# A change to a kernel

A Trainium2 kernel in raw Bass for eight cores. Each change is traced through the code before it is run; then its result is given, and at the end why.

## The inputs

From the reference program:

~~~python
D_MODEL = 2048
BATCH = 4
SEQ = 2048
DEPTH = 1
D_MIX = D_MODEL
D_RET = D_MIX // 2
D_S5 = D_MIX - D_RET
RET_HEADS = 4
RET_HEAD_DIM = D_RET // RET_HEADS
RET_CHUNK = 128
S5_GROUP = 16
S5_GROUPS = D_S5 // S5_GROUP
S5_STATE = 64
S5_DT_MIN = 0.001
S5_DT_MAX = 0.1
D_FF = -(-8 * D_MODEL // (3 * 256)) * 256
N_PROJ = 4 * D_RET + D_S5
ROPE_BASE = 10000.0
EPS = 1e-6
def setup_inputs(seed: int = 0) -> dict:
    key = jax.random.key(seed)
    ks = jax.random.split(key, 24)
    f32 = jnp.float32
    def nrm(k, shape, scale):
        return jax.random.normal(k, shape, f32) * scale
    n_idx = jnp.arange(S5_STATE, dtype=f32)
    x = nrm(ks[0], (BATCH, SEQ, D_MODEL), 1.0)
    c = nrm(ks[1], (BATCH, D_MODEL), 1.0)
    w_ada = nrm(ks[2], (DEPTH, D_MODEL, 6 * D_MODEL), D_MODEL ** -0.5)
    b_ada = nrm(ks[3], (DEPTH, 6 * D_MODEL), 0.01)
    norm1_w = 1.0 + nrm(ks[4], (DEPTH, D_MODEL), 0.02)
    w_in = nrm(ks[5], (DEPTH, D_MODEL, N_PROJ), D_MODEL ** -0.5)
    ret_norm_w = 1.0 + nrm(ks[6], (DEPTH, D_RET), 0.02)
    s5_a_re = -0.5 + nrm(ks[7], (DEPTH, S5_GROUPS, S5_STATE), 0.01)
    s5_a_im = math.pi * n_idx + nrm(ks[8], (DEPTH, S5_GROUPS, S5_STATE), 0.01)
    s5_log_step = jax.random.uniform(ks[9], (DEPTH, S5_GROUPS), f32,
                                     math.log(S5_DT_MIN), math.log(S5_DT_MAX))
    s5_b_re = nrm(ks[10], (DEPTH, S5_GROUPS, S5_STATE, S5_GROUP), (2 * S5_GROUP) ** -0.5)
    s5_b_im = nrm(ks[11], (DEPTH, S5_GROUPS, S5_STATE, S5_GROUP), (2 * S5_GROUP) ** -0.5)
    s5_c_re = nrm(ks[12], (DEPTH, S5_GROUPS, S5_GROUP, S5_STATE), 0.5)
    s5_c_im = nrm(ks[13], (DEPTH, S5_GROUPS, S5_GROUP, S5_STATE), 0.5)
    s5_d = nrm(ks[14], (DEPTH, S5_GROUPS, S5_GROUP), 1.0)
    w_glu = nrm(ks[15], (DEPTH, D_S5, D_S5), D_S5 ** -0.5)
    b_glu = nrm(ks[16], (DEPTH, D_S5), 0.01)
    w_out = nrm(ks[17], (DEPTH, D_MIX, D_MODEL), D_MIX ** -0.5)
    norm2_w = 1.0 + nrm(ks[18], (DEPTH, D_MODEL), 0.02)
    w_gate_up = nrm(ks[19], (DEPTH, D_MODEL, 2 * D_FF), D_MODEL ** -0.5)
    w_down = nrm(ks[20], (DEPTH, D_FF, D_MODEL), D_FF ** -0.5)
    final_norm_w = 1.0 + nrm(ks[21], (D_MODEL,), 0.02)
    return {'x': x, 'c': c, 'w_ada': w_ada, 'b_ada': b_ada, 'norm1_w': norm1_w,
            'w_in': w_in, 'ret_norm_w': ret_norm_w,
            's5_a_re': s5_a_re, 's5_a_im': s5_a_im, 's5_log_step': s5_log_step,
            's5_b_re': s5_b_re, 's5_b_im': s5_b_im, 's5_c_re': s5_c_re, 's5_c_im': s5_c_im,
            's5_d': s5_d, 'w_glu': w_glu, 'b_glu': b_glu, 'w_out': w_out,
            'norm2_w': norm2_w, 'w_gate_up': w_gate_up, 'w_down': w_down,
            'final_norm_w': final_norm_w}
~~~

## The kernel

This version passes the check below. Parts that the changes do not touch are left out, as marked.

~~~python
import collections
import numpy as np
import concourse.bass as bass
import concourse.mybir as mybir
from concourse.bass_utils import run_bass_kernel_spmd
F32 = mybir.dt.float32
BF16 = mybir.dt.bfloat16
AF = mybir.ActivationFunctionType
ALU = mybir.AluOpType
AX = mybir.AxisListType
D = 2048
NT = 1024
# ... lines 13 to 27 left out
def declare(nc):
    d = Names()
    def din(name, shape):
        return nc.dram_tensor(name, list(shape), F32, kind="ExternalInput").ap()
    d.xm = din("xm", [NT, D]); d.xp = din("xp", [NP, D])
    d.tab = din("tab", [128, 360])
    d.w_ada = din("w_ada", [24, 128, 8192]); d.b_ada = din("b_ada", [1, 6 * D]); d.fnw = din("fnw", [1, D])
    d.w_u = din("w_u", [2, 128, 8192]); d.w_kv = din("w_kv", [4, 128, 8192])
    d.w_qk = din("w_qk", [4, 128, 8192]); d.w_vg = din("w_vg", [4, 128, 8192])
    d.lam = din("lam", [128, 640]); d.bc = din("bc", [128, 2048])
# ... lines 38 to 40 left out
    d.ident = din("ident", [128, 128])
# ... lines 42 to 45 left out
    d.out = nc.dram_tensor("out", [NT, D], F32, kind="ExternalOutput").ap()
    d.w1s = nc.dram_tensor("w1s", [8, 128, 1024], BF16, kind="Internal").ap()
    d.cls = nc.dram_tensor("cls", [8, 128, 2, 4, 144], BF16, kind="Internal").ap()
    d.ks = nc.dram_tensor("ks", [8, 16, 8, 128], BF16, kind="Internal").ap()
    return d
class Map:
    def __init__(self, nc, base):
        self.nc, self.at = nc, base
    def __call__(self, name, shape, dt=F32):
        n = int(np.prod(shape[1:])) * (2 if dt == BF16 else 4)
        off = self.at
        self.at = off + -(-n // 32) * 32
        assert self.at <= 229344, (name, self.at)
        return self.nc.alloc_sbuf_tensor_at(name, list(shape), dt, offset=off)
def place(nc):
    t = Names()
    m = Map(nc, 16512)
    t.identb = m("identb", [128, 128], BF16)
# ... lines 64 to 66 left out
    fixb = m.at
    t.tab = m("tab_sb", [128, 360])
    t.tri = t.tab[:, 0:128]; t.pmask = t.tab[:, 128:136]
    t.n1w = t.tab[:, 136:152]; t.n2w = t.tab[:, 152:168]; t.badaT = t.tab[:, 168:264]; t.rnw = t.tab[:, 264:272]; t.bglu = t.tab[:, 272:280]
    t.kscale = t.tab[:, 280:312]; t.vdecay = t.tab[:, 312:344]; t.cT = t.tab[:, 344:360]
# ... lines 72 to 76 left out
    t.crep_at = m.at
    t.crep = m("crep", [128, 16, 128], BF16)
    zone = m.at
    t.hp = m("hp", [128, 16, NP], BF16); t.hm = m("hm", [128, 16, NT], BF16)
    ring = m.at
    t.ring = [m(f"ring{i}", [128, 8192], BF16) for i in range(3)]
    x = m.at
    t.utok = m("utok", [128, 2, 32, 128], BF16)
    t.w1 = [m(f"w1_{i}", [128, 4, 2, 128], BF16) for i in range(2)]
    t.cl = [m(f"cl_{i}", [128, 2, 4, 128], BF16) for i in range(2)]
    t.T = [m(f"T_{i}", [128, 8, 128], BF16) for i in range(2)]
    y = m.at
    m = Map(nc, x)
    t.xs = [m(f"xs{i}", [128, D]) for i in range(2)]; t.xn = [m(f"xn{i}", [128, D], BF16) for i in range(2)]
    t.junk = m("junk", [128, D], BF16)
    assert m.at <= y
    m = Map(nc, y)
    t.lam = m("s5_lam", [128, 640])
    t.Are, t.Aim, t.dtt = t.lam[:, 0:32], t.lam[:, 32:64], t.lam[:, 64:96]
    t.E = t.lam[:, 96:640].rearrange("p (a b) -> p a b", b=32)
    t.ar, t.ph, t.cre, t.cim, t.tA, t.tB, t.tC, t.tD = [m("s5_" + n, [128, 32]) for n in "ar ph cre cim tA tB tC tD".split()]
    vb = m.at
    t.eA, t.eF, t.mag, t.PWre, t.PWim = [m("s5_" + n, [128, 17, 32]) for n in "eA eF mag PWre PWim".split()]
    t.bc = m("s5_bc", [128, 2048])
# ... lines 101 to 116 stand in the diff
    t.vb = [m(f"vb{i}", [128, 4, 8, 16]) for i in range(2)]
    m = Map(nc, y)
    t.ustage = Map(nc, y + 8192)("ustage", [128, 32, 128], BF16)
    t.ssmg = m("ssmg", [128, 8, NT], BF16); t.stateb = m("stateb", [128, 4, 512], BF16)
    heads = m.at
    t.iota = m("iota_sb", [128, 256])
    t.cosp = m("cosp_sb", [128, 8, 128]); t.sinp = m("sinp_sb", [128, 8, 128])
    t.cosC = [m(f"cosC{i}", [128, 256]) for i in range(3)]; t.sinC = [m(f"sinC{i}", [128, 256]) for i in range(3)]
    t.frac = m("frac", [128, 256]); t.fabs = m("fabs", [128, 256]); t.prod = m("prod", [128, 256]); t.turn = m("turn", [128, 256])
    t.m1 = m("m1", [128, 2, 256]); t.m2 = m("m2", [128, 2, 256]); t.w = m("w_s5", [128, 2, 256]); t.r = m("r_s5", [128, 2, 256])
    t.m3 = m("m3", [128, 2, 128]); t.m4 = m("m4", [128, 2, 128])
    t.sp = [m(f"sprev{i}", [128, 2, 128], BF16) for i in range(2)]
    t.ub = [m(f"ub{i}", [128, 2, 256], BF16) for i in range(3)]
    t.ra = m("ra", [128, 2, 128]); t.rb = m("rb", [128, 2, 128])
    t.kp = [m(f"kp{i}", [128, 2, 128], BF16) for i in range(3)]; t.vp = [m(f"vp{i}", [128, 256], BF16) for i in range(3)]
    t.gy = m("gy", [128, 8, 8, 16], BF16)
    m = Map(nc, y)
    t.mixT = m("mixT", [128, 8, NT], BF16)
    m = Map(nc, heads)
    t.g1bc = m("g1bc", [128, D]); t.g2bc = m("g2bc", [128, D])
# ... lines 137 to 139 left out
    t.bst = m("bst", [128, 8, 6]); t.mv = m("mv", [128, 8, 2]); t.rsd = m("rsd", [128, 8])
    m = Map(nc, x)
# ... lines 142 to 144 left out
    assert m.at <= y
    m = Map(nc, zone)
# ... lines 147 to 150 left out
    assert m.at <= zone + 32768
    m = Map(nc, zone)
    t.xres = m("xres", [128, 8, D])
# ... lines 154 to 156 left out
def place_ffn(nc, t, fixb, ring, x, y, heads):
    wo = [ring + 16384 * (SLOT["WO", i] % 3) for i in range(3)]
    tail = Map(nc, heads + 16384)
    t.h2T = [tail(f"h2T{i}", [128, NT], BF16) for i in range(12)]
    crep = Map(nc, t.crep_at)
    t.h2T += [crep(f"h2T{i}", [128, NT], BF16) for i in range(12, 14)]
    m = Map(nc, wo[1])
# ... lines 164 to 166 left out
    m = Map(nc, wo[0])
    t.wgu += [m(f"wgu{i}", [128, 2, 16, 128], BF16) for i in range(1, 3)]
    m = Map(nc, wo[2])
    t.act = [m(f"act{i}", [128, NT], BF16) for i in range(8)]
    m = Map(nc, heads)
    t.act += [m(f"act{i}", [128, NT], BF16) for i in range(8, 12)]
    m = Map(nc, x + 16384)
    t.dw = [m(f"dw{i}", [128, 512]) for i in range(2)]
    t.xn2 = [m(f"xn2_{i}", [128, D], BF16) for i in range(2)]
    assert m.at <= y
    m = Map(nc, x + 18432)
    t.sgb = [m(f"sgb{i}", [128, 512], BF16) for i in range(2)]
    t.act += [m(f"act{i}", [128, NT], BF16) for i in range(12, 16)]
    m = Map(nc, y + 18432)
    t.act.append(m("act16", [128, NT], BF16))
    assert m.at <= heads
    m = Map(nc, fixb)
    t.act.append(m("act17", [128, NT], BF16))
    assert m.at <= t.crep_at
    wd = [Map(nc, x), Map(nc, y)]
    t.wd = [m(f"wd{i}", [128, 18, 512], BF16) for i, m in enumerate(wd)]
    wl = [Map(nc, x), Map(nc, y)]
    t.wl = [wl[i % 2](f"wl{i}", [128, 8, 512], BF16) for i in range(4)]
    m = Map(nc, heads + 16384)
    t.fnw = m("fnw_sb", [128, D]); t.ob = [m(f"ob{i}", [128, D]) for i in range(2)]
    m = Map(nc, y + 16384)
    t.junk2 = m("junk2", [128, D], BF16)
    m = Map(nc, t.crep_at)
    t.junkf = m("junkf", [128, D], BF16)
SEM_NAMES = (
    "d_tab d_identb d_lam d_bc d_Dd d_iota d_us d_rp d_fnw d_kq d_g1 d_g2 "
    "condb crep pe_ada ada vchain p_dve p_act n1_sq n1_sr n1_rs n1_xn n1_tr n1_h n1_hv modp modm moda "
    "cneg vbk bst pbk clb pe_prep prep tz "
    "pe_u u prod turn fr2 tab1 tab ub pe_trp pe_S m12 w scan m34 sprev gelu pe_y pe_ft ft "
    "pe_kv krot kp vp vdec pe_st st "
    "pe_qk rot rot_out pe_vg vg pe_sc scv sca pe_out gst gmv gsr grs yn rtok pe_rt mix "
    "pe_glu sgl ms "
    "pe_wo wm xo n2_sq n2_sr n2_rs n2_xn n2_tr n2_h n2_hv mod2 "
    "pe_gu sl act dmul pe_dn xd fsq fsr frs fob"
).split()
class Sems(collections.namedtuple("Sems", SEM_NAMES)):
    pass
def semaphores(nc):
# ... lines 210 to 216 stand in the diff
class Chain:
    def __init__(self, eng, sem):
        self.eng, self.sem, self.n = eng, sem, 0
    def __call__(self, ins):
        self.n += 1
        ins.then_inc(self.sem, 1)
    def sync(self):
        if self.n:
            self.eng.wait_ge(self.sem, self.n)
def consumed(s, q):
    kind, i = RING[q]
    if kind == "A":
        return s.pe_ada, i + 1
    if kind == "U":
        return s.pe_u, 16 * (i + 1)
    if kind == "KV":
        return s.pe_kv, 8 * (i + 1)
    if kind == "QK":
# ... lines 235 to 240 left out
def landed(e, s, kind, i):
    q = SLOT[kind, i]
    e.wait_ge(s.d_ring[q % 3], 16 * (q // 3 + 1))
# ... lines 244 to 256 left out
def proj_free(e, s, r):
    if r < 3:
        return
    kind, i = PROJ[r - 3]
    if kind == "U":
        e.wait_ge(s.u, i + 1)
    elif kind == "KV":
        e.wait_ge(s.vp, i + 1)
        e.wait_ge(s.krot, 2 * i + 2)
    elif kind == "QK":
        e.wait_ge(s.rot, 2 * i + 2)
    elif kind == "VG":
        e.wait_ge(s.vg, 2 * i + 2)
    elif kind == "GLU":
        e.wait_ge(s.sgl, i + 1)
    elif kind == "A":
        e.wait_ge(s.ada, i + 1)
    else:
        e.wait_ge(s.wm, i + 1)
def bank_bf(t, i):
    return t.b[i][:].bitcast(BF16)
# ... lines 278 to 288 stand in the diff
def normed_out(e, s, j):
    if j < 16:
        e.wait_ge(s.n1_h, j + 1)
    elif j % 2:
        e.wait_ge(s.n1_hv, (j - 16) // 2 + 1)
    else:
        e.wait_ge(s.n1_h, 16 + (j - 16) // 2 + 1)
def kv(*tiles):
    return [("KV", i) for i in tiles]
STEPS = (run("A", 8, 1) + kv(0, 1, 3, 4, 6, 7, 9, 10) + run("U", 16, 14),
         run("U", 31, 1) + kv(12, 13, 14, 16, 17, 18, 20, 21, 22, 24, 25, 26, 28, 29, 30, 31) + run("A", 12, 1) + run("QK", 0, 5))
STEP = {PLACE[tile]: (half, n - 1) for half, tiles in enumerate(STEPS) for n, tile in enumerate(tiles)}
def s5_slot(r):
    return STEP.get(r, (None, None))
LOADS = {("U", 15): (11, 12), ("KV", 7): (13, 14), ("U", 31): (16,), ("KV", 15): (15, 17), ("KV", 23): (19, 18), ("KV", 31): (20, 21)}
PIECES = [(b, 128 * b, min(512, 1024 - 128 * b)) for b in range(8)] + [(b, 128 * b + 512, 512 - 128 * b) for b in range(4)]
POFF = [sum(1024 - 128 * x for x in range(b)) for b in range(8)]
def ffn_tile(i):
    part = 0
    while i >= 4 * PARTS[part] + 32:
        i -= 4 * PARTS[part] + 32
        part += 1
    return part, i
def ffn_index(part, j):
    return sum(4 * n + 32 for n in PARTS[:part]) + j
def down_tile(part, q):
    return (q // 4, q % 4) if part == 2 else (q % 8, q // 8)
def strided(x):
# ... lines 317 to 328 stand in the diff
    for cc in range(8):
        store(cc)
    stored(e, s)
    def mats(cc):
        i = cc % 2
        if cc >= 2:
            e.wait_ge(s.pe_S, 4 * (cc - 1))
        else:
            e.wait_ge(s.tz, 2)
        e.dma_start(out=t.w1[i][:], in_=d.w1s[cc].rearrange("p (a r n) -> p a r n", a=4, r=2)).then_inc(s.d_w1[i], 16)
        if cc >= 2:
            e.wait_ge(s.pe_y, 4 * (cc - 1))
        e.dma_start(out=t.cl[i][:], in_=d.cls[cc, :, :, :, 0:128]).then_inc(s.d_ct[i], 16)
        for k in range(8):
            e.dma_start(out=t.T[i][16 * k:16 * k + 16, :, 0:(k + 1) * 16], in_=d.ks[cc, :, :, (7 - k) * 16:128]).then_inc(s.d_ct[i], 16)
    mats(0); mats(1)
    e.dma_start(out=t.iota[:], in_=d.iota[:]).then_inc(s.d_iota, 16)
    for x, y in ((t.cosp, d.cosp), (t.sinp, d.sinp)):
        e.dma_start(out=x[:].rearrange("p a b -> p (a b)"), in_=y[:]).then_inc(s.d_rp, 16)
    for cc in range(2, 8):
        if cc == 5:
            e.wait_ge(s.pe_trp, 16)
            e.wait_ge(s.u, 24)
            e.dma_start(out=t.utok[:, 0], in_=t.ustage[:]).then_inc(s.d_us, 16)
# ... lines 353 to 360 left out
    for x, y in ((t.cosk, d.cosk), (t.sink, d.sink)):
        e.dma_start(out=x[:], in_=y[:]).then_inc(s.d_kq, 16)
    e.wait_ge(s.ft, 16)
    for x, seg, sem in ((t.g1bc, 2, s.d_g1), (t.g2bc, 5, s.d_g2)):
        e.dma_start(out=x[:], in_=d.b_ada[0:1, seg * D:(seg + 1) * D].partition_broadcast(128)).then_inc(sem, 16)
# ... lines 366 to 368 left out
    for tt in (0, 1, 2, 4, 5, 6, 7, 3):
# ... lines 370 to 375 left out
        e.dma_start(out=t.xres[:, tt, :], in_=strided(d.xm)[tt]).then_inc(s.d_xres[tt], 16)
    e.wait_ge(s.pe_gu, 176)
    e.dma_start(out=t.fnw[:], in_=d.fnw[0:1, :].partition_broadcast(128)).then_inc(s.d_fnw, 16)
    for tt in range(8):
        e.wait_ge(s.fob, tt + 1)
        e.dma_start(out=strided(d.out)[tt], in_=t.ob[tt % 2][:]).then_inc(s.d_out[tt % 2], 16)
    for i in range(2):
        e.wait_ge(s.d_out[i], 64)
def pool_program(nc, d, t, s):
    e = nc.gpsimd
    src = {"A": d.w_ada, "U": d.w_u, "KV": d.w_kv, "QK": d.w_qk, "VG": d.w_vg, "WO": d.w_out}
    def load(q):
        if q >= 3:
            sem, n = consumed(s, q - 3)
            e.wait_ge(sem, n)
        kind, i = RING[q]
        if kind == "A":
            seg, cg = ADA[i]
            w = d.w_ada[seg * 4 + cg]
        else:
# ... lines 396 to 417 stand in the diff
    e.wait_ge(s.p_dve, P_PW)
    pb = Chain(e, s.pbk)
    def c_powers(cc):
        k = slice(4 * cc, 4 * cc + 4)
        def C(x):
            return x[:, k, :].unsqueeze(2).to_broadcast([128, 4, 9, 16])
# ... lines 424 to 454 stand in the diff
        tokens(i)
    load(9); load(10)
    e.wait_ge(s.n1_sq, 16)
    e.wait_ge(s.n1_tr, 32)
    for i in range(2):
        e.memset(t.T[i][:], 0.0).then_inc(s.tz, 1)
    def prefix_key(n):
        e.wait_ge(s.krot, 2 * n + 2)
        if n >= 3:
            e.wait_ge(s.pe_st, n - 2)
        e.tensor_tensor(t.kp[n % 3][:, 0, :], t.ra[:, 0, :], t.rb[:, 1, :], op=ALU.subtract).then_inc(s.kp, 1)
        e.tensor_tensor(t.kp[n % 3][:, 1, :], t.ra[:, 1, :], t.rb[:, 0, :], op=ALU.add).then_inc(s.kp, 1)
    def previous_states(k):
        e.wait_ge(s.m34, 2 * k + 2)
        if k >= 2:
            e.wait_ge(s.pe_y, k - 1)
        e.tensor_tensor(t.sp[k % 2][:, 0, :], t.m3[:, 0, :], t.m4[:, 1, :], op=ALU.subtract).then_inc(s.sprev, 1)
        e.tensor_tensor(t.sp[k % 2][:, 1, :], t.m3[:, 1, :], t.m4[:, 0, :], op=ALU.add).then_inc(s.sprev, 1)
    def whole_turns(k):
        if k == 0:
            e.wait_ge(s.d_iota, 16)
# ... lines 476 to 478 left out
    def rotated(k):
# ... lines 480 to 483 left out
        e.tensor_tensor(t.w[:, 1, :], t.m1[:, 1, :], t.m2[:, 0, :], op=ALU.subtract).then_inc(s.w, 1)
# ... lines 485 to 502 left out
    for r in range(MAIN):
# ... lines 504 to 508 left out
        for q in LOADS.get((kind, i), ()):
            load(q)
    def rotary(j):
# ... lines 512 to 519 left out
        e.tensor_tensor(dst[:, 0, c], t.rt[0][:], t.rt[2][:], op=ALU.subtract).then_inc(s.rot_out, 1)
# ... lines 521 to 537 left out
    while q <= SLOT["VG", 1]:
        load(q)
        q += 1
    for h in range(1, 4):
# ... lines 542 to 546 left out
        while q <= (None, SLOT["VG", 2], SLOT["VG", 3], SLOT["WO", 2])[h]:
            load(q)
            q += 1
    gate(3, 0); gate(3, 1)
    load(q)
# ... lines 552 to 580 left out
def pe_program(nc, d, t, s):
# ... lines 582 to 584 left out
    def ada(r, a):
        bank = r % 3 if a >= 8 else a % 2
        if a >= 8:
            proj_free(e, s, r)
        elif a >= 2:
            e.wait_ge(s.ada, a - 1)
        w = t.ring[landed(e, s, "A", a)]
        for kc in range(16):
            ins = e.matmul(t.b[bank][:], t.crep[:, kc, :], w[:, kc * 512:(kc + 1) * 512], start=(kc == 0), stop=(kc == 15))
        ins.then_inc(s.pe_ada, 1)
    def normed(i):
        e.wait_ge(s.n1_xn, i + 1)
        for half in range(2):
            j = 2 * i + half
            if j >= 3:
                normed_out(e, s, j - 3)
            for f in range(8):
                ins = e.transpose(bank_bf(t, XB[j % 3])[:, f * 128:(f + 1) * 128], t.xn[i % 2][:, (half * 8 + f) * 128:(half * 8 + f + 1) * 128], t.identb[:])
            ins.then_inc(s.n1_tr, 1)
    def s5_matrices(cc):
        def free(q):
            if q >= 2:
                e.wait_ge(s.prep, q - 1)
        e.wait_ge(s.bst, 2 * cc + 2)
        q = 3 * cc
        free(q)
# ... lines 611 to 617 stand in the diff
        for half in range(2):
            q = 3 * cc + 1 + half
            free(q)
            rows = slice(64 * half, 64 * half + 64)
# ... lines 622 to 650 stand in the diff
        cg, j = divmod(i, 16)
        blk, j = divmod(j, 8)
        w = t.ring[landed(e, s, "U", cg)] if j == 0 and blk == 0 else t.ring[SLOT["U", cg] % 3]
        x = t.hm if blk else t.hp
        proj_free(e, s, r)
        if r < 2:
            e.wait_ge(s.ada, 7 + r)
        for kc in range(16):
            if r == 0:
                e.wait_ge(s.modp, kc + 1)
            elif r == 8:
                if kc in MOD_ACT:
                    e.wait_ge(s.moda, MOD_ACT.index(kc) + 1)
                else:
                    e.wait_ge(s.modm, 17 + kc - len([f for f in MOD_ACT if f < kc]))
            ins = e.matmul(t.b[r % 3][:], x[:, kc, j::8] if blk else x[:, kc, j * 128:(j + 1) * 128], w[:, kc * 512:(kc + 1) * 512], start=(kc == 0), stop=(kc == 15))
        ins.then_inc(s.pe_u, 1)
    def kv_tile(r, n):
# ... lines 669 to 684 left out
    def u_blocks(k):
        if k % 16 == 0:
            e.wait_ge(s.u, 16 * (k // 16 + 1))
            if k:
                e.wait_ge(s.d_us, 16)
# ... lines 690 to 694 left out
        for g in range(2):
            for blk in range(2):
                ins = e.transpose(bank_bf(t, 4)[:, (2 * g + blk) * 128:(2 * g + blk + 1) * 128], t.utok[:, blk, l + g, :], t.identb[:])
        ins.then_inc(s.pe_trp, 1)
    def s_block(k):
        cc = k // 4
        if k % 4 == 0:
            e.wait_ge(s.d_w1[cc % 2], 16 * (cc // 2 + 1))
# ... lines 703 to 709 left out
    def outputs(k):
        cc = k // 4
        e.wait_ge(s.sprev, 2 * k + 2)
        if k % 4 == 0:
            e.wait_ge(s.d_ct[cc % 2], 144 * (cc // 2 + 1))
# ... lines 715 to 718 left out
        for g in range(2):
            rows = slice(64 * g, 64 * g + 64)
            o = t.b[(6, 3)[g]][:, (k % 4) * 128:(k % 4 + 1) * 128]
            e.matmul(o, t.ub[k % 3][:, g, 128:256], t.T[cc % 2][:, 2 * (k % 4) + g, :], start=True, stop=False)
            for r in range(2):
                ins = e.matmul(o, t.sp[k % 2][rows, r, :], t.cl[cc % 2][rows, r, k % 4, :], start=False, stop=(r == 1))
        ins.then_inc(s.pe_y, 1)
    def to_features(cc, half):
# ... lines 727 to 730 left out
        for i in range(4 * half, 4 * half + 4):
            ins = e.transpose(bank_bf(t, 4)[:, (4 + i % 4) * 128:(5 + i % 4) * 128], t.gy[:, 7 - i, :, :].rearrange("p g c -> p (g c)"), t.identb[:])
# ... lines 733 to 755 left out
    for r in range(MAIN):
# ... lines 757 to 764 left out
        else:
            ada(r, i)
        s5_after(r)
        if r < 8:
            normed(8 + r)
# ... lines 770 to 825 left out
    def ret_transpose(h, half):
# ... lines 827 to 829 left out
        for dc in range(2):
            for i in range(4):
                ins = e.transpose(bank_bf(t, 3)[:, (dc * 4 + i) * 128:(dc * 4 + i + 1) * 128], t.rtok[4 * half + i][:, dc * 128:(dc + 1) * 128], t.identb[:])
# ... lines 833 to 844 left out
    for h in range(4):
# ... lines 846 to 854 left out
        for a in ADA_QK[h]:
            ada(r, a)
# ... lines 857 to 866 left out
        for a in ADA_VG[h]:
            ada(r, a)
            r += 1
        if h == 0:
            glu(r)
            r += 16
            ada(r, 16)
# ... lines 874 to 881 left out
    def norm2_transpose(tt):
        e.wait_ge(s.n2_xn, tt + 1)
        for half in range(2):
# ... lines 885 to 887 left out
            for f in range(8):
                ins = e.transpose(bank_bf(t, 4 + j % 4)[:, f * 128:(f + 1) * 128], t.xn2[tt % 2][:, (half * 8 + f) * 128:(half * 8 + f + 1) * 128], t.identb[:])
# ... lines 890 to 949 left out
def act_program(nc, d, t, s):
    e = nc.scalar
    e.wait_ge(s.d_tab, 16)
    e.activation(t.condb[:], t.cT[:], AF.Silu).then_inc(s.condb, 1)
    def square(i):
        tokens_landed(e, s, i)
        if i:
            e.wait_ge(s.n1_sq, i)
        e.activation(t.junk[:], token_tile(t, i)[:], AF.Square, accum_out=t.ssq[:, i:i + 1]).then_inc(s.n1_sq, 1)
        e.wait_ge(s.n1_sq, i + 1)
        if i == 0:
            e.wait_ge(s.p_dve, 2)
        e.activation(t.rstd[:, i:i + 1], t.ssq[:, i:i + 1], AF.Sqrt, scale=1.0 / D, bias=t.eps[:, 0:1]).then_inc(s.n1_sr, 1)
    def normed(i):
        for half in range(2 if i < 8 else 1):
            j = 2 * i + half
            h, c = (t.hp, i * 128) if i < 8 else (t.hm, (i - 8) * 128)
            e.wait_ge(s.n1_tr, j + 1)
            if i == 8:
                stored(e, s)
            e.copy(h[:, half * 8:half * 8 + 8, c:c + 128], bank_bf(t, XB[j % 3]).rearrange("p (a b) -> p a b", a=8)).then_inc(s.n1_h, 1)
    def s5_matrices(cc):
        i = cc % 4
        if cc >= 4:
            e.wait_ge(s.d_st[i], 48)
        for k in range(3):
            q = 3 * cc + k
            e.wait_ge(s.pe_prep, q + 1)
            if k == 0:
                e.copy(t.w1o[i][:], bank_bf(t, 6 + q % 2)).then_inc(s.prep, 1)
            else:
                e.copy(t.ko[i][:, k - 1::2, :], t.b[6 + q % 2][0:16, :].rearrange("p (a b) -> p a b", a=4)).then_inc(s.prep, 1)
    e.wait_ge(s.d_lam, 16)
    e.activation(t.dtt[:], t.dtt[:], AF.Exp).then_inc(s.p_act, 1)
    e.wait_ge(s.p_dve, P_EA)
    e.activation(t.mag[:], t.eA[:], AF.Exp).then_inc(s.p_act, 1)
    e.wait_ge(s.p_dve, P_F)
    e.activation(t.PWim[:], t.eF[:], AF.Sin, scale=TWO_PI).then_inc(s.p_act, 1)
    e.activation(t.eA[:], t.eF[:], AF.Abs).then_inc(s.p_act, 1)
    e.wait_ge(s.p_act, 4)
# ... lines 990 to 1004 stand in the diff
    s5_matrices(7)
    square(8)
    def tables(k):
        i = k % 3
        if k >= 3:
            e.wait_ge(s.m34, 2 * k - 4)
        e.wait_ge(s.fr2, k + 1)
        e.activation(t.sinC[i][:], t.frac[:], AF.Sin, scale=-TWO_PI).then_inc(s.tab, 1)
        e.activation(t.fabs[:], t.frac[:], AF.Abs).then_inc(s.tab1, 1)
        e.wait_ge(s.tab1, k + 1)
        e.activation(t.cosC[i][:], t.fabs[:], AF.Sin, scale=-TWO_PI, bias=t.halfpi[:, 0:1]).then_inc(s.tab, 1)
    def turns(k):
        if k == 0:
            e.wait_ge(s.d_iota, 16)
        else:
            e.wait_ge(s.fr2, k)
        e.activation(t.prod[:], t.iota[:], AF.Copy, scale=t.ph8[:, k:k + 1]).then_inc(s.prod, 1)
    def u_tile(r, i):
# ... lines 1023 to 1044 left out
    def u_blocks(k):
# ... lines 1046 to 1048 left out
        e.copy(t.ub[k % 3][:], bank_bf(t, 4)[:, 0:512].rearrange("p (a b) -> p a b", a=2)).then_inc(s.ub, 1)
# ... lines 1050 to 1055 left out
    def to_features(cc, half):
        e.wait_ge(s.pe_ft, 2 * cc + half + 1)
        e.copy(t.ssmg[:, cc, half * 512:half * 512 + 512], bank_bf(t, 4)[:, 512:1024]).then_inc(s.ft, 1)
# ... lines 1059 to 1079 left out
    for r in range(MAIN):
# ... lines 1081 to 1084 left out
        if kind == "U":
            u_tile(r, i)
            if r < 8:
                if r < 7:
                    square(9 + r)
                normed(8 + r)
# ... lines 1091 to 1117 left out
    def mixed(h, half):
# ... lines 1119 to 1122 left out
        for dc in range(2):
            e.activation(t.mixT[:, 2 * h + dc, half * 512:half * 512 + 512], bank_bf(t, 3)[:, dc * 512:dc * 512 + 512], AF.Copy, scale=t.rnw[:, 2 * h + dc:2 * h + dc + 1]).then_inc(s.mix, 1)
# ... lines 1125 to 1155 left out
    def square2(tt):
# ... lines 1157 to 1161 left out
        e.activation(t.rstd2[:, tt:tt + 1], t.ssq2[:, tt:tt + 1], AF.Sqrt, scale=1.0 / D, bias=t.eps[:, 0:1]).then_inc(s.n2_sr, 1)
    def normed2(tt):
# ... lines 1164 to 1166 left out
        for f in range(8):
            e.activation(t.h2T[f][:, tt * 128:(tt + 1) * 128], bank_bf(t, 4 + 2 * tt % 4)[:, f * 128:(f + 1) * 128], AF.Identity,
# ... lines 1169 to 1181 left out
    for tt in range(8):
# ... lines 1183 to 1188 left out
        e.activation(t.rstdf[:, tt:tt + 1], q, AF.Sqrt, scale=1.0 / D, bias=t.eps[:, 0:1]).then_inc(s.fsr, 1)
P_EA, P_F, P_PW = 6, 12, 14
def dve_program(nc, d, t, s):
# ... lines 1192 to 1202 left out
    def magnitudes():
        e.wait_ge(s.d_lam, 16)
# ... lines 1205 to 1209 left out
        assert p.n == P_EA
    def turns():
        v(e.tensor_scalar(t.tB[:], t.ph[:], 8.0, None, op0=ALU.mult))
        v(e.tensor_scalar(t.tC[:], t.tB[:], ROUND, -ROUND, op0=ALU.add, op1=ALU.add))
        v(e.tensor_tensor(t.ph8[:], t.tB[:], t.tC[:], op=ALU.subtract))
# ... lines 1215 to 1217 left out
        v(e.tensor_tensor(t.eF[:], t.eF[:], t.eA[:], op=ALU.subtract))
        assert p.n == P_F
    def input_matrices():
# ... lines 1221 to 1223 left out
        assert p.n == P_PW
# ... lines 1225 to 1236 left out
        v(e.tensor_tensor(t.tC[:], t.tA[:], t.Aim[:], op=ALU.mult))
        v(e.tensor_tensor(t.cim[:], t.cim[:], t.tC[:], op=ALU.subtract))
        v(e.tensor_tensor(t.cim[:], t.cim[:], t.tD[:], op=ALU.mult))
        def bc(x):
            return x[:].unsqueeze(2).to_broadcast([128, 32, 16])
        e.wait_ge(s.d_bc, 16)
        v(e.tensor_tensor(t.bbre[:], t.Bre[:], bc(t.cre), op=ALU.mult))
        v(e.tensor_tensor(t.tE[:], t.Bim[:], bc(t.cim), op=ALU.mult))
        v(e.tensor_tensor(t.bbre[:], t.bbre[:], t.tE[:], op=ALU.subtract))
        v(e.tensor_tensor(t.bbim[:], t.Bim[:], bc(t.cre), op=ALU.mult))
        v(e.tensor_tensor(t.tE[:], t.Bre[:], bc(t.cim), op=ALU.mult))
        v(e.tensor_tensor(t.bbim[:], t.bbim[:], t.tE[:], op=ALU.add))
        e.wait_ge(s.d_tab, 16)
        e.tensor_scalar(t.vdecm[:], t.vdecay[:], t.pmask[:, 0:1], None, op0=ALU.mult).then_inc(s.vdec, 1)
    def b_powers(cc):
        k = slice(4 * cc, 4 * cc + 4)
        def B(x):
            return x[:, k, :].unsqueeze(2).to_broadcast([128, 4, 8, 16])
# ... lines 1255 to 1267 stand in the diff
        seg, cg = ADA[a]
        bank = t.b[PLACE["A", a] % 3 if a >= 8 else a % 2]
        c = slice(cg * 512, (cg + 1) * 512)
        f = slice(4 * cg, 4 * cg + 4)
        e.wait_ge(s.pe_ada, a + 1)
        if seg in (2, 5):
            g = t.g1bc if seg == 2 else t.g2bc
            e.wait_ge(s.d_g1 if seg == 2 else s.d_g2, 16)
            e.tensor_tensor(g[:, c], bank[:], g[:, c], op=ALU.add).then_inc(s.ada, 1)
            return
        vc.sync()
        if a > 8:
            e.wait_ge(s.mod2, a - 8)
        for i in range(4):
            ins = e.scalar_tensor_tensor(t.diag[:, i, :], bank[:, i * 128:(i + 1) * 128], 1.0, t.identb[:], op0=ALU.mult, op1=ALU.mult, accum_out=t.ared[:, i:i + 1])
        ins.then_inc(s.ada, 1)
        e.wait_ge(s.ada, a + 1)
        b = t.badaT[:, seg * 16 + 4 * cg:seg * 16 + 4 * cg + 4]
        if seg in (0, 3):
            out = t.sh1 if seg == 0 else t.sh2
            ins = e.tensor_tensor(out[:, f], t.ared[:], b, op=ALU.add)
        else:
            out, w = (t.a1, t.n1w) if seg == 1 else (t.a2, t.n2w)
            vc(e.scalar_tensor_tensor(t.ared2[:], t.ared[:], 1.0, b, op0=ALU.add, op1=ALU.add)); vc.sync()
            ins = e.tensor_tensor(out[:, f], t.ared2[:], w[:, f], op=ALU.mult)
        if seg in (0, 1):
            vc(ins); vc.sync()
        else:
            ins.then_inc(s.mod2, 1)
    def normed(i):
        q = t.rstd[:, i:i + 1]
        e.wait_ge(s.n1_sr, i + 1)
        e.reciprocal(q, q).then_inc(s.n1_rs, 1)
        e.wait_ge(s.n1_rs, i + 1)
        if i >= 2:
            e.wait_ge(s.n1_tr, 2 * i - 2)
        e.tensor_scalar(t.xn[i % 2][:], token_tile(t, i)[:], q, None, op0=ALU.mult).then_inc(s.n1_xn, 1)
    def modulate(h, fc, sem):
        e.tensor_scalar(h, h, t.a1[:, fc:fc + 1], t.sh1[:, fc:fc + 1], op0=ALU.mult, op1=ALU.add).then_inc(sem, 1)
    e.wait_ge(s.d_identb, 16)
    def second_half(i):
        c = (i - 8) * 128
        e.wait_ge(s.n1_tr, 2 * i + 2)
        if i == 8:
            stored(e, s)
        e.tensor_copy(t.hm[:, 8:16, c:c + 128], bank_bf(t, XB[(2 * i + 1) % 3]).rearrange("p (a b) -> p a b", a=8)).then_inc(s.n1_hv, 1)
    magnitudes()
# ... lines 1315 to 1336 stand in the diff
        normed(i)
        if i > 8:
            second_half(i - 1)
        if i == 12:
            normed_out(e, s, 22); normed_out(e, s, 23)
        if i >= 12:
            for fc in range(4 * i - 48, 4 * i - 44):
                modulate(t.hm[:, fc, 0:512], fc, s.modm)
    second_half(15)
    normed_out(e, s, 30); normed_out(e, s, 31)
    for fc in range(16):
        if fc not in MOD_ACT:
            modulate(t.hm[:, fc, 512:1024], fc, s.modm)
    def phases(k):
        if k:
            e.wait_ge(s.tab, 2 * k)
        e.wait_ge(s.turn, k + 1)
        e.wait_ge(s.prod, k + 1)
        e.scalar_tensor_tensor(t.frac[:], t.turn[:], ROUND, t.prod[:], op0=ALU.subtract, op1=ALU.subtract).then_inc(s.fr2, 1)
    def two(x, c=slice(0, 256)):
        return x[:, c].unsqueeze(1).to_broadcast([128, 2, c.stop - c.start])
    def rotate(k):
        S = t.b[5][:].rearrange("p (a b) -> p a b", a=2)
        e.wait_ge(s.pe_S, k + 1)
        e.wait_ge(s.tab, 2 * k + 2)
# ... lines 1362 to 1379 left out
    def prefix_key(r, n):
        k = t.b[r % 3][:, 0:256].rearrange("p (a b) -> p a b", a=2)
        e.wait_ge(s.pe_kv, n + 1)
        e.wait_ge(s.d_rp, 32)
# ... lines 1384 to 1404 left out
    for r in range(MAIN):
# ... lines 1406 to 1409 left out
        elif kind == "A":
            ada(i)
        s5_last(r)
    def qk_tile(r, j):
# ... lines 1414 to 1420 left out
        elif q == 4 and h == 0:
            e.wait_ge(s.d_kq, 32)
# ... lines 1423 to 1438 left out
    def group_norm(h, half):
        for g in (2 * half, 2 * half + 1):
# ... lines 1441 to 1444 left out
            for k in range(2):
                y = t.b[6 + (i // 2) % 2][:, k * 256:(k + 1) * 256]
                e.bn_stats(t.bst[:, 2 * g + k, :], y).then_inc(s.gst, 1)
            for k in range(2):
                e.wait_ge(s.gst, i + k + 1)
                e.bn_aggr(t.mv[:, 2 * g + k, :], t.bst[:, 2 * g + k, :]).then_inc(s.gmv, 1)
# ... lines 1451 to 1453 left out
            for k in range(2):
# ... lines 1455 to 1457 left out
                e.tensor_scalar(t.yn[k][:], y, t.mv[:, 2 * g + k, 0:1], t.rsd[:, 2 * g + k:2 * g + k + 1], op0=ALU.subtract, op1=ALU.mult).then_inc(s.yn, 1)
    for h in range(4):
# ... lines 1460 to 1466 left out
        for a in ADA_QK[h]:
            ada(a)
        scores(h)
        for a in ADA_VG[h]:
            ada(a)
        if h == 0:
# ... lines 1473 to 1476 left out
            ada(16)
# ... lines 1478 to 1492 left out
    def normed2(tt):
        e.wait_ge(s.n2_tr, 2 * tt + 2)
        for f in range(8, 16):
            e.tensor_scalar(t.h2T[f][:, tt * 128:(tt + 1) * 128], bank_bf(t, 5 + 2 * tt % 4)[:, (f - 8) * 128:(f - 7) * 128],
# ... lines 1497 to 1516 left out
    def last_norm(tt):
# ... lines 1518 to 1521 left out
        if tt == 0:
            e.wait_ge(s.d_fnw, 16)
# ... lines 1524 to 1563 left out
def make_in_maps(inp):
# ... lines 1565 to 1594 left out
    def beside(a, b):
        return weights(np.concatenate([a.reshape(D, 4, 1, 256), b.reshape(D, 4, 1, 256)], axis=2).reshape(D, 2048), 512)
    def rows(a):
# ... lines 1598 to 1602 left out
    lam = np.concatenate([pair2(g("s5_a_re")[0]), pair2(g("s5_a_im")[0]), pair2(np.repeat(g("s5_log_step")[0][:, None], 64, axis=1)),
# ... lines 1604 to 1608 left out
    common = dict(
        w_ada=weights(g("w_ada")[0], 512), b_ada=g("b_ada")[0][None, :], fnw=g("final_norm_w")[None, :],
        w_u=weights(u, 512), w_kv=beside(k, v), w_qk=beside(q, k), w_vg=beside(v, gg),
        lam=np.ascontiguousarray(lam), bc=np.ascontiguousarray(bc),
# ... lines 1613 to 1616 left out
        ident=np.eye(128, dtype=f32),
        iota=np.tile(np.arange(1, 257, dtype=f32)[None, :], (128, 1)),
        cosp=rows(cos_all), sinp=rows(sin_all),
    )
    maps = []
    for r in range(8):
# ... lines 1623 to 1625 left out
        m["xm"] = np.ascontiguousarray(x[b, here])
        m["xp"] = np.ascontiguousarray(x[b, order])
        m["tab"] = np.ascontiguousarray(np.concatenate([tri, np.full((128, 8), float(half), f32)] + table + [pl(c[b], 16)], axis=1))
# ... lines 1629 to 1632 left out
        maps.append(m)
# ... lines 1634 to 1643 left out
~~~

## The check

Each version is built for the chip and then run in the instruction-level simulator with its race detector on. The run must end, and the outputs must be finite and agree with the reference within bounds. A version can fail by a data race, a semaphore race, a deadlock, NaN or inf, wrong values, a read of memory that it has not written, or a refusal by the build. The simulator fills memory that was never written with NaN and refuses most reads of bytes that still belong to an earlier tile.

## Change 1, to the kernel above

~~~diff
--- before.py
+++ after.py
@@ -101,16 +101,17 @@
     t.Bre, t.Bim, t.Cre, t.Cim = [t.bc[:, i * 512:(i + 1) * 512].rearrange("p (a b) -> p a b", b=16) for i in range(4)]
     t.Crn, t.bbre, t.bbim, t.tE = [m("s5_" + n, [128, 32, 16]) for n in "Crn bbre bbim tE".split()]
     t.pb = [m(f"pb{i}", [128, 4, 9, 16]) for i in range(2)]
-    t.Bst = [m(f"Bst{r}", [128, 4, 8, 16], BF16) for r in range(2)]
+    t.Bst = [[m(f"Bst{r}{i}", [128, 4, 8, 16], BF16) for r in range(2)] for i in range(1)]
     t.CLb = [m(f"CLb{i}", [128, 2, 4, 9, 16], BF16) for i in range(2)]
     t.w1o = [m(f"w1o{i}", [128, 1024], BF16) for i in range(2)]; t.ko = [m(f"ko{i}", [16, 8, 128], BF16) for i in range(2)]
     t.Dd = m("Dd", [16, 1024], BF16)
     t.xs.append(m("xs2", [128, D]))
     m = Map(nc, zone + 32768)
-    t.CLb += [m(f"CLb{i}", [128, 2, 4, 9, 16], BF16) for i in range(2, 4)]
+    t.CLb += [m(f"CLb{i}", [128, 2, 4, 9, 16], BF16) for i in range(2, 8)]
+    t.Bst.append([m(f"Bst{r}1", [128, 4, 8, 16], BF16) for r in range(2)])
     t.w1o += [m(f"w1o{i}", [128, 1024], BF16) for i in range(2, 4)]; t.ko += [m(f"ko{i}", [16, 8, 128], BF16) for i in range(2, 4)]
-    m = Map(nc, zone + 49152)
-    t.xs += [m(f"xs{i}", [128, D]) for i in range(3, 5)]
+    assert m.at <= zone + 57344
+    t.xs.append(Map(nc, zone + 57344)("xs3", [128, D]))
     m = Map(nc, y)
     t.xm = [m(f"xm{i}", [128, D]) for i in range(3)] + t.xs[2:3]
     m = Map(nc, vb)
@@ -210,7 +211,7 @@
     s = Sems(*[nc.alloc_semaphore(n) for n in SEM_NAMES])
     def slots(name, k):
         return [nc.alloc_semaphore(f"{name}{i}") for i in range(k)]
-    s.d_ring = slots("d_ring", 3); s.d_xs = slots("d_xs", 5); s.d_xm = slots("d_xm", 4); s.d_st = slots("d_st", 4); s.d_w1 = slots("d_w1", 2); s.d_ct = slots("d_ct", 2)
+    s.d_ring = slots("d_ring", 3); s.d_xs = slots("d_xs", 4); s.d_xm = slots("d_xm", 4); s.d_st = slots("d_st", 4); s.d_w1 = slots("d_w1", 2); s.d_ct = slots("d_ct", 2)
     s.d_xres = slots("d_xres", 8); s.d_q = slots("d_q", 1)
     s.d_wgu = slots("d_wgu", 3); s.d_wd = slots("d_wd", 2); s.d_wl = slots("d_wl", 4); s.d_out = slots("d_out", 2)
     return s
@@ -278,11 +279,11 @@
 XB = (3, 4, 5)
 MOD_ACT = (2, 5, 7, 10, 13, 15)
 def token_tile(t, i):
-    return t.xs[i % 5] if i < 8 else t.xm[i % 4]
+    return t.xs[i % 4] if i < 8 else t.xm[i % 4]
 def token_sem(s, i):
-    return s.d_xs[i % 5] if i < 8 else s.d_xm[i % 4]
+    return s.d_xs[i % 4] if i < 8 else s.d_xm[i % 4]
 def tokens_landed(e, s, i):
-    e.wait_ge(token_sem(s, i), 16 * (i // 5 + 1 if i < 8 else (i - 8) // 4 + 1))
+    e.wait_ge(token_sem(s, i), 16 * (i // 4 + 1 if i < 8 else (i - 8) // 4 + 1))
 def stored(e, s):
     for i in range(4):
         e.wait_ge(s.d_st[i], 96)
@@ -317,12 +318,10 @@
     return x.rearrange("(c i) f -> i c f", i=8)
 def sp_program(nc, d, t, s):
     e = nc.sync
-    e.dma_start(out=t.tab[:], in_=d.tab[:]).then_inc(s.d_tab, 16)
-    e.dma_start(out=t.lam[:], in_=d.lam[:]).then_inc(s.d_lam, 16)
     def store(cc):
         i = cc % 4
         e.wait_ge(s.clb, 2 * cc + 2)
-        e.dma_start(out=d.cls[cc].rearrange("p r a b -> p (r a b)"), in_=t.CLb[i][:].rearrange("p r a e c -> p (r a e c)")).then_inc(s.d_st[i], 16)
+        e.dma_start(out=d.cls[cc].rearrange("p r a b -> p (r a b)"), in_=t.CLb[cc][:].rearrange("p r a e c -> p (r a e c)")).then_inc(s.d_st[i], 16)
         e.wait_ge(s.prep, 3 * cc + 3)
         e.dma_start(out=d.w1s[cc], in_=t.w1o[i][:]).then_inc(s.d_st[i], 16)
         e.dma_start(out=d.ks[cc], in_=t.ko[i][:]).then_inc(s.d_st[i], 16)
@@ -396,22 +395,23 @@
             w = d.w_glu if kind == "GLU" else src[kind][i]
         e.dma_start(out=t.ring[q % 3][:], in_=w).then_inc(s.d_ring[q % 3], 16)
     def tokens(i):
-        if 5 <= i < 8:
-            e.wait_ge(s.n1_xn, i - 4)
+        if 4 <= i < 8:
+            e.wait_ge(s.n1_xn, i - 3)
         elif i == 11:
             e.wait_ge(s.n1_xn, 8)
         elif i >= 12:
             e.wait_ge(s.n1_xn, i - 3)
         x = d.xp[i * 128:(i + 1) * 128, :] if i < 8 else d.xm[(i - 8) * 128:(i - 7) * 128, :]
         e.dma_start(out=token_tile(t, i)[:], in_=x).then_inc(token_sem(s, i), 16)
+    e.dma_start(out=t.lam[:], in_=d.lam[:]).then_inc(s.d_lam, 16)
+    e.dma_start(out=t.tab[:], in_=d.tab[:]).then_inc(s.d_tab, 16)
     e.dma_start(out=t.bc[:], in_=d.bc[:]).then_inc(s.d_bc, 16)
-    tokens(0)
-    load(0)
+    tokens(0); load(0)
     e.dma_start(out=t.identb[:], in_=d.ident[:]).then_inc(s.d_identb, 16)
     tokens(1); load(1)
     e.dma_start(out=t.Dd[:], in_=d.Ddiag[:]).then_inc(s.d_Dd, 16)
     tokens(2); load(2)
-    tokens(3); tokens(4)
+    tokens(3)
     e.wait_ge(s.d_bc, 16)
     e.tensor_scalar(t.Crn[:], t.Cre[:], -1.0, None, op0=ALU.mult).then_inc(s.cneg, 1)
     e.wait_ge(s.cneg, 1)
@@ -424,31 +424,27 @@
         def W(x):
             return x[:, 8:17, k].rearrange("p e k -> p k e").unsqueeze(3).to_broadcast([128, 4, 9, 16])
         x, y = t.pb
-        if cc >= 4:
-            e.wait_ge(s.pe_prep, 3 * (cc - 4) + 3)
-            e.wait_ge(s.d_st[cc % 4], 48)
         if cc:
             e.wait_ge(s.clb, 2 * cc)
         pb(e.tensor_tensor(x[:], C(t.Cre), W(t.PWre), op=ALU.mult))
         pb(e.tensor_tensor(y[:], C(t.Cim), W(t.PWim), op=ALU.mult)); pb.sync()
-        e.tensor_tensor(t.CLb[cc % 4][:, 0], x[:], y[:], op=ALU.subtract).then_inc(s.clb, 1)
+        e.tensor_tensor(t.CLb[cc][:, 0], x[:], y[:], op=ALU.subtract).then_inc(s.clb, 1)
         e.wait_ge(s.clb, 2 * cc + 1)
         pb(e.tensor_tensor(x[:], C(t.Crn), W(t.PWim), op=ALU.mult))
         pb(e.tensor_tensor(y[:], C(t.Cim), W(t.PWre), op=ALU.mult)); pb.sync()
-        e.tensor_tensor(t.CLb[cc % 4][:, 1], x[:], y[:], op=ALU.subtract).then_inc(s.clb, 1)
+        e.tensor_tensor(t.CLb[cc][:, 1], x[:], y[:], op=ALU.subtract).then_inc(s.clb, 1)
     c_powers(0)
-    load(3); tokens(5)
-    c_powers(1)
-    load(4); tokens(6)
-    c_powers(2)
-    load(5); tokens(7)
+    load(3); tokens(4)
+    c_powers(1); c_powers(2)
+    load(4); tokens(5)
     c_powers(3); c_powers(4)
-    load(6)
+    load(5); tokens(6)
     c_powers(5)
+    load(6); tokens(7)
+    c_powers(6)
     load(7)
-    c_powers(6)
+    c_powers(7)
     load(8)
-    c_powers(7)
     e.wait_ge(s.bst, 16)
     e.wait_ge(s.clb, 16)
     for i in range(8, 16):
@@ -611,7 +607,7 @@
         for pair in range(4):
             for r in range(2):
                 k = pair * 2 + r
-                ins = e.transpose(bank_bf(t, 6 + q % 2)[:, k * 128:(k + 1) * 128], t.Bst[r][:, pair].rearrange("p a b -> p (a b)"), t.identb[:])
+                ins = e.transpose(bank_bf(t, 6 + q % 2)[:, k * 128:(k + 1) * 128], t.Bst[cc % 2][r][:, pair].rearrange("p a b -> p (a b)"), t.identb[:])
         ins.then_inc(s.pe_prep, 1)
         e.wait_ge(s.clb, 2 * cc + 2)
         e.wait_ge(s.d_Dd, 16)
@@ -622,29 +618,27 @@
             for pair in range(4):
                 g = 8 * cc + 2 * pair + half
                 for r in range(2):
-                    ins = e.matmul(t.b[6 + q % 2][0:16, pair * 128:(pair + 1) * 128], t.Bst[r][rows, pair, 0, :],
-                                   t.CLb[cc % 4][rows, r, pair, 1:9, :].rearrange("p a b -> p (a b)"), start=(r == 0), stop=(r == 1))
+                    ins = e.matmul(t.b[6 + q % 2][0:16, pair * 128:(pair + 1) * 128], t.Bst[cc % 2][r][rows, pair, 0, :],
+                                   t.CLb[cc][rows, r, pair, 1:9, :].rearrange("p a b -> p (a b)"), start=(r == 0), stop=(r == 1))
                     if r == 0:
                         e.matmul(t.b[6 + q % 2][0:16, pair * 128 + 112:(pair + 1) * 128], t.identb[0:16, 0:16], t.Dd[:, g * 16:(g + 1) * 16], start=False, stop=False)
             ins.then_inc(s.pe_prep, 1)
     e.wait_ge(s.crep, 1)
     e.wait_ge(s.d_identb, 16)
-    normed(0); ada(None, 0)
-    normed(1); ada(None, 1)
+    ada(None, 0); normed(0)
+    ada(None, 1); normed(1)
     s5_matrices(0)
-    normed(2); ada(None, 2)
+    normed(2)
     s5_matrices(1)
-    normed(3); normed(4)
+    ada(None, 2); normed(3)
     s5_matrices(2)
-    ada(None, 3)
-    s5_matrices(3)
-    normed(5)
-    s5_matrices(4)
-    ada(None, 4)
+    ada(None, 3); normed(4)
+    s5_matrices(3); s5_matrices(4)
+    ada(None, 4); normed(5)
     s5_matrices(5)
-    normed(6); ada(None, 5)
+    ada(None, 5); normed(6)
     s5_matrices(6)
-    normed(7); ada(None, 6)
+    ada(None, 6); normed(7)
     s5_matrices(7)
     ada(None, 7)
     def u_tile(r, i):
@@ -990,15 +984,15 @@
     e.activation(t.PWre[:], t.eA[:], AF.Sin, scale=-TWO_PI, bias=t.halfpi[:, 0:1]).then_inc(s.p_act, 1)
     square(0); normed(0)
     square(1); normed(1)
-    square(2)
     s5_matrices(0)
-    normed(2)
+    square(2); normed(2)
     s5_matrices(1)
     square(3); normed(3)
+    s5_matrices(2)
     square(4); normed(4)
-    s5_matrices(2); s5_matrices(3)
+    s5_matrices(3); s5_matrices(4)
     square(5); normed(5)
-    s5_matrices(4); s5_matrices(5)
+    s5_matrices(5)
     square(6); normed(6)
     s5_matrices(6)
     square(7); normed(7)
@@ -1255,13 +1249,14 @@
         def W(x):
             return x[:, 0:8, k].rearrange("p e k -> p k e").unsqueeze(3).to_broadcast([128, 4, 8, 16])
         x, y = t.vb
+        if cc >= 2:
+            e.wait_ge(s.pe_prep, 3 * cc - 3)
         if cc:
-            e.wait_ge(s.pe_prep, 3 * cc)
             e.wait_ge(s.bst, 2 * cc)
         for r, (pa, pb, op) in enumerate(((t.PWre, t.PWim, ALU.subtract), (t.PWim, t.PWre, ALU.add))):
             vb(e.tensor_tensor(x[:], B(t.bbre), W(pa), op=ALU.mult))
             vb(e.tensor_tensor(y[:], B(t.bbim), W(pb), op=ALU.mult)); vb.sync()
-            e.tensor_tensor(t.Bst[r][:], x[:], y[:], op=op).then_inc(s.bst, 1)
+            e.tensor_tensor(t.Bst[cc % 2][r][:], x[:], y[:], op=op).then_inc(s.bst, 1)
             e.wait_ge(s.bst, 2 * cc + r + 1)
     vb = Chain(e, s.vbk)
     def ada(a):
@@ -1315,22 +1310,25 @@
     turns()
     normed(0)
     input_matrices()
-    normed(1); ada(0)
+    ada(0); normed(1)
     b_powers(0)
-    ada(1); normed(2)
+    ada(1)
     b_powers(1)
-    ada(2); normed(3); normed(4)
-    b_powers(2); b_powers(3)
-    ada(3); normed(5)
+    normed(2)
+    b_powers(2)
+    ada(2); normed(3)
+    b_powers(3)
+    ada(3); normed(4)
     b_powers(4); b_powers(5)
-    ada(4); normed(6)
+    ada(4); normed(5)
     b_powers(6)
-    ada(5); normed(7)
+    ada(5); normed(6)
     b_powers(7)
+    ada(6); normed(7)
     e.wait_ge(s.n1_h, 16)
     for fc in range(12):
         modulate(t.hp[:, fc, :], fc, s.modp)
-    ada(6); ada(7)
+    ada(7)
     for fc in range(12, 16):
         modulate(t.hp[:, fc, :], fc, s.modp)
     for i in range(8, 16):
~~~

### Trace

1. The hunks, in order.
 - `place`: `t.Bst` becomes two pairs. `t.CLb` goes from 4 to 8 buffers, six of them at `zone + 32768`. `xs3` moves to `zone + 57344` and `xs4` goes.
 - `semaphores`: `d_xs` goes from 5 to 4.
 - `token_tile`, `token_sem`, `tokens_landed`: modulus 5 becomes 4.
 - `sp_program`: the `tab` and `lam` loads leave, and `store` reads `t.CLb[cc]`.
 - `pool_program`: `tokens` waits are renumbered, `lam` and `tab` are loaded here, and `c_powers` writes `CLb[cc]` and loses its waits on `pe_prep` and `d_st`. Loads are reordered.
 - `pe_program`: `Bst[cc % 2]`, `CLb[cc]`, new order.
 - `act_program`: new order of `square`, `normed`, `s5_matrices`.
 - `dve_program`: the `b_powers` wait becomes `3 * cc - 3` from cc = 2. New order.

2. Space at `zone + 32768`. Each `CLb` is 2·4·9·16·2 = 2304 bytes, so six take 13824. Two `Bst` at 1024 bring 15872, two `w1o` at 2048 bring 19968, and two `ko` at 2048 bring 24064. The assert allows 57344 − 32768 = 24576, so it holds with 512 to spare. `xs3` takes 8192 and ends at `zone + 65536`, where the old `xs4` ended. In the `y` region the first `Bst` pair has the old size, so nothing there shifts. The names `Bst00 Bst10 Bst01 Bst11` are distinct.

3. Can `hm` be written over the buffers that lie in it? ACT `normed(8)` and DVE `second_half(8)` both call `stored`, which needs 96 on each `d_st`: two stores of three DMAs at 16. All stores must then have landed, and those stores waited on `prep` up to 24, so PE has finished with `CLb` and `Bst[1]`. For `xs3`, its last reader is DVE `normed(7)`. DVE `second_half(8)`, which writes there, waits `n1_tr` 18, which needs `n1_xn` 9, after `normed(7)`. Closed by `e.wait_ge(s.n1_tr, 2 * i + 2)`.

4. Token slots. Tile 4 reuses slot 0 and waits `n1_xn` 1, tile 7 reuses slot 3 and waits 4. DVE increments `n1_xn` after waiting `n1_sr`, so ACT's square has read the slot too. Expected counts are 16 for i < 4 and 32 for 4..7. Tile 11 goes to `xs2`, last held by tile 6; `n1_xn` 8 covers that. Closed.

5. `Bst` reuse. `b_powers(2)` waits `pe_prep` 3, all of `s5_matrices(0)`. `b_powers(5)` waits 12, through `s5_matrices(3)`. `b_powers(7)` waits 18, through 5. Each pair is free when overwritten. `vb` is reused under `wait_ge(s.bst, 2 * cc)`. Closed.

6. Does the new order deadlock?
 - PE runs a0 n0 a1 n1 s0 n2 s1 a2 n3 s2 a3 n4 s3 s4 a4 n5 s5 a5 n6 s6 a6 n7 s7 a7.
 - DVE runs n0 a0 n1 b0 a1 b1 n2 b2 a2 n3 b3 a3 n4 b4 b5 a4 n5 b6 a5 n6 b7 a6 n7.
 - ACT runs n0 n1 s0 n2 s1 n3 s2 n4 s3 s4 n5 s5 n6 s6 n7 s7.
 - DVE a2 needs PE a2, after s1, which needs b1 and n2, both earlier. DVE n4 needs ACT square 4, after s2, which needs b2. DVE b5 needs s3, which needs b3 and PE n4, both earlier. DVE a4 needs PE a4, after s4 and so b4. DVE a6 needs s6, hence b6. DVE n7 needs ACT s6.
 - Pool: `load(5)` needs `pe_ada` 3, after s1, whose `clb` 4 is earlier. `load(7)` needs 5, after s4, whose `clb` 10 was produced before. `load(8)` needs 6, after s5, with `clb` 12 earlier.
 No cycle is found.

7. The `lam` and `tab` moves. Their readers wait `d_lam` 16 and `d_tab` 16 whatever queue issues them. Closed.

8. The blocks removed from `c_powers`: `wait_ge(s.pe_prep, 3 * (cc - 4) + 3)` and `wait_ge(s.d_st[cc % 4], 48)`. For the data of `CLb` they are no longer needed, since every cc has its own buffer. Did the `d_st` wait serve another purpose? `d_st[i]` still has four slots with `i = cc % 4`. Another consumer stays in ACT: `if cc >= 4: e.wait_ge(s.d_st[i], 48)`, guarding `w1o[i]` and `ko[i]`.

9. Increments of `d_st[0]`: store(0) issues three DMAs of 16 (`cls`, `w1s`, `ks`), giving 48. Store(4) issues its `cls` DMA first, after only `e.wait_ge(s.clb, 2 * cc + 2)`, that is `clb` 10. In the old code `clb` 10 came from a `c_powers(4)` that had waited `d_st[0]` 48, so store(4) could not add before all three DMAs of store(0) had landed.

10. Does something else now hold back store(4)'s `cls` DMA?
 - Pool reaches `c_powers(4)` after `load(4); tokens(5)`, which wait on `pe_ada` 2 and `n1_xn` 2. No `d_st` wait lies on that path.
 - SP itself must pass store(3), which waits `prep` 12. ACT gives `prep` 12 at the end of `s5_matrices(3)`, before its `d_st[0]` wait at the start of `s5_matrices(4)`.
 - SP does not wait on `d_st` between stores; `stored(e, s)` comes after all eight.
 So the issue of store(4)'s `cls` is unordered with both the completion of store(0) and ACT's wait.

11. Can the count 48 then be met differently? With `cls`(0) = 16 and `w1s`(0) = 16 landed, `ks`(0) in flight and the last 16 made up of part of `ks`(0)'s increment and part of `cls`(4)'s, `d_st[0]` reads 48 and ACT passes while `ks`(0) may still be reading `ko[0]`. All these DMAs leave from the SP queue; could queue order rescue it? The Trainium skill's DMA page states that completion is not FIFO per issuing engine, and that two in-flight DMAs sharing a semaphore can satisfy a wait before the earlier one has landed. So it does not close.

12. The other slots. Store(5)'s `cls` needs SP past store(4), that is `prep` 15 from ACT `s5_matrices(4)`, which precedes ACT's wait on `d_st[1]` in `s5_matrices(5)`. It is unordered in the same way; slots 2 and 3 follow the pattern. The `w1s` and `ks` DMAs of store(4) do wait `prep` 15, after ACT's wait, so only the `cls` increment is loose. The final count 96 is unaffected.

13. Weighing. Space, slots, `Bst` reuse and engine order close. The open fault is the `d_st[i] >= 48` wait in ACT, which `cls` increments of the next round can help meet. In simulated time store(0) probably lands early, so values would likely stay right, and the overwrite of `w1o` or `ko` is only a consequence. The ordering fault holds on every schedule and concerns the semaphore itself. The forecast is that the race detector reports a semaphore race on `d_st`.

Verdict before the run: it fails with a semaphore race (chance of passing: 8 in 100).

### Result

The version failed with a semaphore race.

~~~text
SemaphoreRace: SP (I-278) increments semaphore 215:d_st0 from 48 to 64 and is not ordered after Activation (I-11545)'s wait for it >= 48, which can be met by SP (I-258) (incremented it to 16), SP (I-260) (incremented it to 32), SP (I-261) (incremented it to 48) and also by SP (I-260) (incremented it to 32), SP (I-261) (incremented it to 48) and this update: on hardware the wait may pass after either.
~~~

## Why change 1 failed

Another version passed the same check. Against the failing version:

~~~diff
--- before.py
+++ after.py
@@ -195,7 +195,7 @@
     m = Map(nc, t.crep_at)
     t.junkf = m("junkf", [128, D], BF16)
 SEM_NAMES = (
-    "d_tab d_identb d_lam d_bc d_Dd d_iota d_us d_rp d_fnw d_kq d_g1 d_g2 "
+    "d_tab d_identb d_lam d_bc d_cls d_Dd d_iota d_us d_rp d_fnw d_kq d_g1 d_g2 "
     "condb crep pe_ada ada vchain p_dve p_act n1_sq n1_sr n1_rs n1_xn n1_tr n1_h n1_hv modp modm moda "
     "cneg vbk bst pbk clb pe_prep prep tz "
     "pe_u u prod turn fr2 tab1 tab ub pe_trp pe_S m12 w scan m34 sprev gelu pe_y pe_ft ft "
@@ -286,7 +286,8 @@
     e.wait_ge(token_sem(s, i), 16 * (i // 4 + 1 if i < 8 else (i - 8) // 4 + 1))
 def stored(e, s):
     for i in range(4):
-        e.wait_ge(s.d_st[i], 96)
+        e.wait_ge(s.d_st[i], 64)
+    e.wait_ge(s.d_cls, 128)
 def normed_out(e, s, j):
     if j < 16:
         e.wait_ge(s.n1_h, j + 1)
@@ -321,7 +322,7 @@
     def store(cc):
         i = cc % 4
         e.wait_ge(s.clb, 2 * cc + 2)
-        e.dma_start(out=d.cls[cc].rearrange("p r a b -> p (r a b)"), in_=t.CLb[cc][:].rearrange("p r a e c -> p (r a e c)")).then_inc(s.d_st[i], 16)
+        e.dma_start(out=d.cls[cc].rearrange("p r a b -> p (r a b)"), in_=t.CLb[cc][:].rearrange("p r a e c -> p (r a e c)")).then_inc(s.d_cls, 16)
         e.wait_ge(s.prep, 3 * cc + 3)
         e.dma_start(out=d.w1s[cc], in_=t.w1o[i][:]).then_inc(s.d_st[i], 16)
         e.dma_start(out=d.ks[cc], in_=t.ko[i][:]).then_inc(s.d_st[i], 16)
@@ -405,9 +406,9 @@
         e.dma_start(out=token_tile(t, i)[:], in_=x).then_inc(token_sem(s, i), 16)
     e.dma_start(out=t.lam[:], in_=d.lam[:]).then_inc(s.d_lam, 16)
     e.dma_start(out=t.tab[:], in_=d.tab[:]).then_inc(s.d_tab, 16)
+    e.dma_start(out=t.identb[:], in_=d.ident[:]).then_inc(s.d_identb, 16)
     e.dma_start(out=t.bc[:], in_=d.bc[:]).then_inc(s.d_bc, 16)
     tokens(0); load(0)
-    e.dma_start(out=t.identb[:], in_=d.ident[:]).then_inc(s.d_identb, 16)
     tokens(1); load(1)
     e.dma_start(out=t.Dd[:], in_=d.Ddiag[:]).then_inc(s.d_Dd, 16)
     tokens(2); load(2)
@@ -965,7 +966,7 @@
     def s5_matrices(cc):
         i = cc % 4
         if cc >= 4:
-            e.wait_ge(s.d_st[i], 48)
+            e.wait_ge(s.d_st[i], 32)
         for k in range(3):
             q = 3 * cc + k
             e.wait_ge(s.pe_prep, q + 1)
~~~

`store` puts three increments of 16 on `d_st[i]`: the `cls` DMA after `e.wait_ge(s.clb, 2 * cc + 2)`, then `w1s` and `ks` after `prep`. ACT's `s5_matrices(cc)`, for cc >= 4, waits `e.wait_ge(s.d_st[i], 48)` before rewriting `t.w1o[i]` and `t.ko[i]`.

Before the change, `c_powers(4)` waited `d_st[0]` >= 48 ahead of the `clb` increments that release store(4)'s `cls`. The change gives every `cc` its own `CLb` and deletes that wait. Store(4)'s `cls` then needs only `clb` 10 and SP past store(3), which needs `prep` 12; ACT gives that before its own wait. So I-278 (store(4)'s `cls`, since 48 to 64 is the fourth increment on `d_st[0]`) is ordered neither after I-11545 nor after the store(0) increments that it counts, and the message says the wait may be met by I-260, I-261 and this update.

The rule is in the message and on the DMA page: DMAs in flight sharing a semaphore can fill a count before the earlier one has landed.

The repair moves `cls` to `d_cls` and lowers the waits to 32 and 64; the earlier `identb` load in the same diff does not touch `d_st`. The second-round `w1s` and `ks` wait for `prep` 3·cc + 3, which follows ACT's wait, so this is a cure.

A chip could be harmed: ACT might overwrite `w1o[0]` or `ko[0]` while a store still reads them; not run.

The trace in hindsight. The forecast was right, by the real cause. Steps 8 to 11 decided it: the deleted `d_st` wait, the old ordering through `clb` 10, and the early `cls` increment. The message confirms it on `d_st0`, although its example omits I-258 where step 11 counts `ks`(0) only in part; either leaves one store not wholly counted.



Step 6 did not follow every wait, some lying in left-out lines; the later pass, with the same engine orders apart from Pool's earlier `identb` load, settles that no deadlock arises in the simulator. Step 12's slots 1 to 3 are not named by the message; the repair covers them.

To carry over. When a buffer gets more copies and its reuse wait is deleted, check whether that wait also kept the next round's DMA increments off a semaphore, on which another engine waits for an intermediate count, until the increments which that count needs had landed.
